# PSUM bank assignment for the interleaved Strassen projection units and the memory key/value projection

A Trainium2 kernel in Tile, reviewed for correctness before it was run.

## The reference

~~~python
import jax, jax.numpy as jnp
from jax import lax
import numpy as np
D_MODEL = 1024
BATCH = 1
SEQ = 1024
DEPTH = 1
CHUNK = 64
MEM_LEN = 256
CONV_DIM = D_MODEL
CONV_WIDTH = 3
SB_HEADS = 16
SB_HEAD_DIM = 64
SB_DIM = SB_HEADS * SB_HEAD_DIM
SB_BLOCK = 128
X_HEADS = 4
X_HEAD_DIM = 256
X_DIM = X_HEADS * X_HEAD_DIM
N_BRANCH = 3
D_FF = 4 * D_MODEL
EPS = 1e-6
IN_SPLITS = [CONV_DIM, CONV_DIM, CONV_DIM, SB_DIM, SB_DIM, SB_DIM, X_DIM, N_BRANCH * D_MODEL]
IN_COLS = int(sum(IN_SPLITS))
kernel_name = "hybrid_conv_stickbreaking_memxattn_block"
def rms_norm(x, g):
    xf = x.astype(jnp.float32)
    y = xf * lax.rsqrt(jnp.mean(xf * xf, axis=-1, keepdims=True) + EPS)
    return (y * g.astype(jnp.float32)).astype(x.dtype)
def causal_depthwise_conv(u, w):
    c = u.shape[-1]
    return lax.conv_general_dilated(
        u, w.astype(u.dtype)[:, None, :], window_strides=(1,),
        padding=[(CONV_WIDTH - 1, 0)],
        dimension_numbers=("NWC", "WIO", "NWC"),
        feature_group_count=c)
def stick_breaking_attention(q, k, v):
    seq = q.shape[2]
    scale = q.shape[-1] ** -0.5
    outs = []
    for start in range(0, seq, SB_BLOCK):
        end = start + SB_BLOCK
        qb = q[:, :, start:end]
        kb = k[:, :, :end]
        vb = v[:, :, :end]
        z = jnp.einsum("bhqd,bhkd->bhqk", qb, kb).astype(jnp.float32) * scale
        t_idx = start + jnp.arange(SB_BLOCK)[:, None]
        s_idx = jnp.arange(end)[None, :]
        past = s_idx < t_idx
        log_beta = jax.nn.log_sigmoid(z)
        log_1mb = jnp.where(past, jax.nn.log_sigmoid(-z), 0.0)
        between = lax.cumsum(log_1mb, axis=3, reverse=True) - log_1mb
        a = jnp.where(past, jnp.exp(log_beta + between), 0.0)
        outs.append(jnp.einsum("bhqk,bhkd->bhqd", a.astype(vb.dtype), vb))
    return jnp.concatenate(outs, axis=2)
def memory_cross_attention(xq, mem_n, w_mem_kv, q_norm_g, k_norm_g):
    b, s, _ = xq.shape
    m = mem_n.shape[1]
    q = xq.reshape(b, s, X_HEADS, X_HEAD_DIM)
    kv = mem_n @ w_mem_kv
    k, v = jnp.split(kv, 2, axis=-1)
    k = k.reshape(b, m, X_HEADS, X_HEAD_DIM)
    v = v.reshape(b, m, X_HEADS, X_HEAD_DIM)
    q = rms_norm(q, q_norm_g)
    k = rms_norm(k, k_norm_g)
    scores = jnp.einsum("bqhd,bkhd->bhqk", q, k).astype(jnp.float32) * (X_HEAD_DIM ** -0.5)
    p = jax.nn.softmax(scores, axis=-1).astype(v.dtype)
    o = jnp.einsum("bhqk,bkhd->bqhd", p, v)
    return o.reshape(b, s, X_DIM)
def setup_inputs(seed: int = 0) -> dict:
    key = jax.random.key(seed)
    ks = jax.random.split(key, 20)
    f32 = jnp.float32
    def nrm(k, shape, fan_in):
        return jax.random.normal(k, shape, f32) * (fan_in ** -0.5)
    def gain(k, shape):
        return 1.0 + 0.02 * jax.random.normal(k, shape, f32)
    L = DEPTH
    return {
        "x": jax.random.normal(ks[0], (BATCH, SEQ, D_MODEL), f32),
        "mem": jax.random.normal(ks[1], (BATCH, MEM_LEN, D_MODEL), f32),
        "g_mix": gain(ks[2], (L, D_MODEL)),
        "g_mem": gain(ks[3], (L, D_MODEL)),
        "w_in": nrm(ks[4], (L, D_MODEL, IN_COLS), D_MODEL),
        "conv_w": nrm(ks[5], (L, CONV_WIDTH, CONV_DIM), CONV_WIDTH),
        "w_conv_out": nrm(ks[6], (L, CONV_DIM, D_MODEL), CONV_DIM),
        "w_sb_out": nrm(ks[7], (L, SB_DIM, D_MODEL), SB_DIM),
        "q_norm_g": gain(ks[8], (L, X_HEAD_DIM)),
        "k_norm_g": gain(ks[9], (L, X_HEAD_DIM)),
        "w_mem_kv": nrm(ks[10], (L, D_MODEL, 2 * X_DIM), D_MODEL),
        "w_x_out": nrm(ks[11], (L, X_DIM, D_MODEL), X_DIM),
        "w_out": nrm(ks[12], (L, D_MODEL, D_MODEL), D_MODEL),
        "g_mlp": gain(ks[13], (L, D_MODEL)),
        "w_up": nrm(ks[14], (L, D_MODEL, D_FF), D_MODEL),
        "w_down": nrm(ks[15], (L, D_FF, D_MODEL), D_FF),
    }
def reference(x, mem, g_mix, g_mem, w_in, conv_w, w_conv_out, w_sb_out, q_norm_g,
              k_norm_g, w_mem_kv, w_x_out, w_out, g_mlp, w_up, w_down):
    b, s, d = x.shape
    split_idx = list(np.cumsum(IN_SPLITS)[:-1])
    for l in range(DEPTH):
        h = rms_norm(x, g_mix[l])
        proj = h @ w_in[l]
        c_h, c_b, c_c, sq, sk, sv, xq, gate_pre = jnp.split(proj, split_idx, axis=-1)
        y_conv = (c_b * causal_depthwise_conv(c_c * c_h, conv_w[l])) @ w_conv_out[l]
        to_heads = lambda t: t.reshape(b, s, SB_HEADS, SB_HEAD_DIM).transpose(0, 2, 1, 3)
        o_sb = stick_breaking_attention(to_heads(sq), to_heads(sk), to_heads(sv))
        y_sb = o_sb.transpose(0, 2, 1, 3).reshape(b, s, SB_DIM) @ w_sb_out[l]
        mem_n = rms_norm(mem, g_mem[l])
        y_x = memory_cross_attention(xq, mem_n, w_mem_kv[l], q_norm_g[l], k_norm_g[l]) @ w_x_out[l]
        gates = jax.nn.sigmoid(gate_pre.astype(jnp.float32)).astype(x.dtype)
        gates = gates.reshape(b, s, N_BRANCH, d)
        merged = gates[:, :, 0] * y_conv + gates[:, :, 1] * y_sb + gates[:, :, 2] * y_x
        x = x + merged @ w_out[l]
        h2 = rms_norm(x, g_mlp[l])
        x = x + jnp.square(jax.nn.relu(h2 @ w_up[l])) @ w_down[l]
    return x
_drawn_inputs = setup_inputs
def setup_inputs(seed=0):
    import zlib
    import numpy as np
    out = dict(_drawn_inputs(seed))
    spreads = {}
    factors = {'g_mix': 2.896, 'g_mem': 8.0, 'q_norm_g': 8.0, 'k_norm_g': 8.0, 'g_mlp': 12.154}
    for name, (base, spread) in spreads.items():
        noise = np.random.default_rng([zlib.crc32(name.encode()), seed]).standard_normal(out[name].shape)
        drawn = base * np.exp(spread * noise) if base else spread * noise
        out[name] = __import__('jax').numpy.asarray(drawn.astype(out[name].dtype))
    for name, factor in factors.items():
        out[name] = (out[name] * factor).astype(out[name].dtype)
    return out
~~~

## The kernel before

This version deadlocked:

~~~text
DeadlockException: Deadlock detected!
Tile d_199_1036 (needed by I-1037, InstMatmult from kernel.py::154) is waiting for a slot of tag 'd' of pool 'ps_d' (bufs=3); all of that tag's slots are held by d_138_700, d_156_819, d_182_965.
Tile raw_221_1196 (needed by I-1197, InstDMACopy from kernel.py::61) is waiting for a slot of tag 'raw' of pool 'rawp' (bufs=4); all of that tag's slots are held by raw_159_837, raw_160_839, raw_192_1009, raw_193_1011.
If the tiles on a line above must be live at the same time, raise bufs= for their tag or give some of them another tag.
  line 1072, in kernel: with tile.TileContext(nc) as tc:
~~~

Parts that the change does not touch are left out, as marked.

~~~python
from contextlib import ExitStack
import numpy as np
import concourse.bass as bass
import concourse.tile as tile
from concourse import mybir
from concourse.masks import make_identity
from concourse._compat import with_exitstack
F32 = mybir.dt.float32
F32R = mybir.dt.float32r
AF = mybir.ActivationFunctionType
ALU = mybir.AluOpType
AX = mybir.AxisListType
P = 128
T = 1024
D = 1024
M = 256
KT = D // P
NPAIR = 8
NXH = 4
NM = M // P
FF = 4096
NQ = 4
EPS = 1e-6
C_CONV, C_GMIX, C_GMEM, C_GMLP, C_GQ, C_GK, C_N = 0, 24, 32, 40, 48, 50, 52
CT_H, CT_B, CT_C, CT_Q, CT_K, CT_XQ, CT_G = 0, 8, 16, 24, 32, 48, 56
N_PAGES = 40
# ... lines 27 to 29 left out
def block_kernel(ctx, tc, x, mem, small, w_in, w_v, w_kv, w_co, w_so, w_xo, w_out, w_up, w_dn, out):
    nc = tc.nc
    const = ctx.enter_context(tc.tile_pool(name="const", bufs=1))
    rawp = ctx.enter_context(tc.tile_pool(name="rawp", bufs=4))
    whlp = ctx.enter_context(tc.tile_pool(name="whlp", bufs=3))
    pgp = ctx.enter_context(tc.tile_pool(name="pgp", bufs=N_PAGES))
    stp = ctx.enter_context(tc.tile_pool(name="stp", bufs=8))
    hpp = ctx.enter_context(tc.tile_pool(name="hpp", bufs=3))
    ps_d = ctx.enter_context(tc.tile_pool(name="ps_d", bufs=3, space=bass.MemoryType.PSUM))
    ps_z = ctx.enter_context(tc.tile_pool(name="ps_z", bufs=2, space=bass.MemoryType.PSUM))
    ps_t = ctx.enter_context(tc.tile_pool(name="ps_t", bufs=2, space=bass.MemoryType.PSUM))
    ps_o = ctx.enter_context(tc.tile_pool(name="ps_o", bufs=1, space=bass.MemoryType.PSUM))
    dram = ctx.enter_context(tc.tile_pool(name="dram", bufs=1, space=bass.MemoryType.DRAM))
# ... lines 43 to 46 left out
    def page(dt=F32R, shape=(P, 1024)):
        return pgp.tile(list(shape), dt, tag="pg", name=nm("pg"))
    def stat(n):
        return stp.tile([P, n], F32, tag=f"st{n}", name=nm("st"))
    def pd():
        return ps_d.tile([P, 512], F32, tag="d", name=nm("d"))
    def pz():
        return ps_z.tile([P, 512], F32, tag="z", name=nm("z"))
    def pt():
        return ps_t.tile([P, 512], F32, tag="t", name=nm("t"))
    def po():
        return ps_o.tile([P, 512], F32, tag="o", name=nm("o"))
    def load(src):
        raw = rawp.tile([P, 1024], F32, tag="raw", name=nm("raw"))
# ... lines 61 to 68 left out
            tc.keep_in_program_order(b)
    def halves(raw, paged=False):
        if paged:
            hl = (page(), page())
        else:
            w = whlp.tile([P, 2, 1024], F32R, tag="whl", name=nm("whl"))
            hl = (w[:, 0, :], w[:, 1, :])
        split_w(raw, hl)
        return hl
    def unit(src, paged=False):
        return halves(load(src), paged)
    def split(src, hi, lo, scale=None):
        if scale is None:
            nc.scalar.copy(hi, src)
            nc.vector.tensor_tensor(out=lo, in0=src, in1=f32v(hi), op=ALU.subtract)
        else:
            nc.scalar.activation(hi, src, AF.Copy, scale=scale)
            nc.vector.scalar_tensor_tensor(
                out=lo, in0=src, scalar=scale, in1=f32v(hi), op0=ALU.mult, op1=ALU.subtract
            )
    def mm3(ps, pairs):
        n = len(pairs)
        for i, ((ah, al), (bh, bl)) in enumerate(pairs):
            nc.tensor.matmul(ps, lhsT=ah, rhs=bh, start=i == 0, stop=False)
            nc.tensor.matmul(ps, lhsT=ah, rhs=bl, start=False, stop=False)
            nc.tensor.matmul(ps, lhsT=al, rhs=bh, start=False, stop=i == n - 1)
    def cut(hl, a, b):
        return (hl[0][:, a:b], hl[1][:, a:b])
    ident = const.tile([P, P], F32, name="ident")
    make_identity(nc, ident)
    sm = const.tile([P, C_N], F32, name="sm")
    nc.sync.dma_start(out=sm, in_=small)
    mhalf = const.tile([P, 8], F32, name="mhalf")
    nc.vector.memset(mhalf, -0.5)
    ones = const.tile([P, 1], F32, name="ones")
    nc.vector.memset(ones, 1.0)
    zero = const.tile([P, 1], F32, name="zero")
    nc.vector.memset(zero, 0.0)
    def rstd(ss, n, dim):
        a = stat(n)
        nc.vector.tensor_scalar(
            out=a, in0=ss, scalar1=1.0 / dim, scalar2=EPS, op0=ALU.mult, op1=ALU.add
        )
        r = stat(n)
        nc.gpsimd.tensor_tensor(out=r, in0=a, in1=mhalf[:, 0:n], op=ALU.pow)
        return r
    def normed(src):
        ss = stat(1)
        xn = page(F32)
        nc.scalar.activation(xn, src, AF.Square, accum_out=ss)
        r = rstd(ss, 1, D)
        nc.vector.tensor_scalar_mul(xn, src, r)
        return xn
    def load_rows(src, r0, n):
        tiles = []
        for i in range(n):
            t = page(F32)
            nc.sync.dma_start(out=t, in_=src[r0 + i * P : r0 + (i + 1) * P, :])
            tiles.append(t)
        return tiles
    def norm_transpose(rows, dst, gcol):
        n = len(rows) * P
        for k in range(KT):
            tp = pt()
            for i, r in enumerate(rows):
                nc.tensor.transpose(tp[:, i * P : (i + 1) * P], r[:, k * P : (k + 1) * P], ident)
            hi, lo = dst(k)
            split(tp[:, 0:n], hi, lo, scale=sm[:, gcol + k : gcol + k + 1])
            yield
    def run(gen):
        for _ in gen:
            pass
    def chain(*gens):
        for g in gens:
            yield from g
    def fill(gen, n):
        for _ in range(n):
            next(gen, None)
    def weave(a, b, n=1):
        for _ in a:
            fill(b, n)
        run(b)
    def mm3_steps(ps, pairs, cuts=2):
        n = len(pairs)
        for i, ((ah, al), (bh, bl)) in enumerate(pairs):
            nc.tensor.matmul(ps, lhsT=ah, rhs=bh, start=i == 0, stop=False)
            nc.tensor.matmul(ps, lhsT=ah, rhs=bl, start=False, stop=False)
            nc.tensor.matmul(ps, lhsT=al, rhs=bh, start=False, stop=i == n - 1)
            if (i + 1) % (n // cuts) == 0:
                yield
    def project_steps(w, th, done, cuts=2):
        ps = pd()
        yield from mm3_steps(
            ps, [(cut(w, k * P, (k + 1) * P), hx(k, th)) for k in range(KT)], cuts
        )
        done(ps)
    def project(w, th):
        got = []
        for _ in project_steps(w, th, got.append):
            pass
        return got[0]
    order = tc.keep_in_program_order
    def vec(out, a, op, b):
        order(nc.vector.tensor_tensor(out=out, in0=a, in1=b, op=op))
    def act(out, in_, f=AF.Copy, **kw):
        order(nc.scalar.activation(out, in_, f, **kw))
    def flat(t):
        return t.rearrange("p a b -> p (a b)")
    def pair(dt=F32):
        return page(dt, (P, 2, 512))
    owed = []
    def settle():
        while owed:
            lo, src, hi = owed.pop(0)
            vec(lo, src, ALU.subtract, f32v(hi))
    def split_o(src, hi, lo):
        act(hi, src)
        settle()
        owed.append((lo, src, hi))
    def split_pair(t):
        hi, lo = pair(F32R), pair(F32R)
        split_o(flat(t), flat(hi), flat(lo))
        return [(hi[:, j, :], lo[:, j, :]) for j in range(2)]
    def whl_pair(src):
        w = whlp.tile([P, 2, 1024], F32R, tag="whl", name=nm("whl"))
        split_o(src, w[:, 0, :], w[:, 1, :])
        return [cut((w[:, 0, :], w[:, 1, :]), j * 512, j * 512 + 512) for j in range(2)]
    def chain_mm(ps, a, b, first=False, last=False):
        n = len(a)
        settle()
        for i, ((ah, al), (bh, bl)) in enumerate(zip(a, b)):
            go = dict(skip_group_check=not first)
            m_ = nc.tensor.matmul(ps, lhsT=ah, rhs=bh, start=first and i == 0, stop=False, **go)
            if i == 0:
                order(m_)
            nc.tensor.matmul(ps, lhsT=ah, rhs=bl, start=False, stop=False, **go)
            nc.tensor.matmul(ps, lhsT=al, rhs=bh, start=False, stop=i == n - 1, **go)
    class Seconds:
        def __init__(self, gcol, keep=None):
            self.gcol, self.keep = gcol, keep
            self.h = {n: [None] * 4 for n in ("11", "21", "12", "22", "t1", "t2", "t3", "t4")}
            self.raw, self.new, self.p22 = [None] * 4, [None] * 4, None
        def tile(self, rows, k, dst):
            tp = pt()
            for i, r in enumerate(rows):
                nc.tensor.transpose(tp[:, i * P : (i + 1) * P], r[:, k * P : (k + 1) * P], ident)
            nc.scalar.activation(dst, tp, AF.Copy, scale=sm[:, self.gcol + k : self.gcol + k + 1])
        def first(self, rows):
            for kk in range(4):
                raw = self.raw[kk] = pair()
                for j in range(2):
                    self.tile(rows, kk + 4 * j, raw[:, j, :])
                    yield
                hi, lo = pair(F32R), pair(F32R)
                split(flat(raw), flat(hi), flat(lo))
                self.h["11"][kk], self.h["21"][kk] = ((hi[:, j, :], lo[:, j, :]) for j in range(2))
        def second_a(self, rows, kk):
            r0, r1, ta = self.raw[kk], pair(), pair()
            for j in range(2):
                self.tile(rows, kk + 4 * j, r1[:, j, :])
            if self.keep:
                nc.gpsimd.dma_start(out=self.keep[kk // 2][:, kk % 2, :], in_=r1[:, 0, :])
            vec(ta[:, 0, :], r1[:, 0, :], ALU.subtract, r0[:, 0, :])
            vec(ta[:, 1, :], r1[:, 1, :], ALU.subtract, ta[:, 0, :])
            self.h["t1"][kk], self.h["t2"][kk] = split_pair(ta)
            vec(r0[:, 0, :], r1[:, 1, :], ALU.subtract, r1[:, 0, :])
            vec(r0[:, 1, :], r0[:, 1, :], ALU.subtract, ta[:, 1, :])
            self.new[kk] = r1
        def second_b(self, kk):
            self.h["t3"][kk], self.h["t4"][kk] = split_pair(self.raw[kk])
            if kk % 2 == 0:
                self.p22 = pair(F32R), pair(F32R)
            j = kk % 2
            self.h["22"][kk] = tuple(t_[:, j, :] for t_ in self.p22)
            split_o(self.new[kk][:, 1, :], *self.h["22"][kk])
    def col4(w):
        return [cut(w, kk * P, kk * P + P) for kk in range(4)]
    class Unit:
        def __init__(self, s1, s2, sec):
            self.s1_, self.s2_, self.h = s1, s2, sec.h
        def load(self):
            self.r1 = load(self.s1_)
            self.r2 = load(self.s2_)
        def w1(self):
            self.a11, self.a12 = whl_pair(self.r1)
        def w2(self):
            self.sa = pair()
            a21, a22 = self.r2[:, 0:512], self.r2[:, 512:1024]
            vec(self.sa[:, 1, :], a21, ALU.add, a22)
            vec(self.sa[:, 0, :], self.sa[:, 1, :], ALU.subtract, self.r1[:, 0:512])
            self.s2, self.s1 = whl_pair(flat(self.sa))
        def w3(self):
            sb = pair()
            vec(sb[:, 0, :], self.r1[:, 0:512], ALU.subtract, self.r2[:, 0:512])
            vec(sb[:, 1, :], self.r1[:, 512:1024], ALU.subtract, self.sa[:, 0, :])
            self.s3, self.s4 = whl_pair(flat(sb))
        def w4(self):
            w = pair(F32R)
            self.a22 = (w[:, 0, :], w[:, 1, :])
            split_o(self.r2[:, 512:1024], *self.a22)
        def half(self):
            return hpp.tile([P, 512], F32, tag="hp", name=nm("xh"))
        def p1(self):
            self.a, self.x0 = pd(), self.half()
            chain_mm(self.a, col4(self.a11), self.h["11"], first=True)
            act(self.x0, self.a)
        def p2(self):
            c = pz()
            chain_mm(c, col4(self.a12), self.h["21"], first=True, last=True)
            vec(self.dst(0, 0), c, ALU.add, self.x0)
            self.post(0, 0)
        def p6(self):
            chain_mm(self.a, col4(self.s2), self.h["t2"])
            self.xu = pair()
            act(self.xu[:, 0, :], self.a)
        def p5(self):
            self.c = pz()
            chain_mm(self.c, col4(self.s1), self.h["t1"], first=True)
            act(self.xu[:, 1, :], self.c)
        def p7(self):
            chain_mm(self.a, col4(self.s3), self.h["t3"])
            vec(self.dst(1, 1), self.a, ALU.add, self.xu[:, 1, :])
            self.post(1, 1)
        def p3(self):
            chain_mm(self.c, col4(self.s4), self.h["22"], last=True)
            vec(self.dst(0, 1), self.c, ALU.add, self.xu[:, 0, :])
            self.post(0, 1)
        def p4(self):
            chain_mm(self.a, col4(self.a22), self.h["t4"], last=True)
            self.direct(self.a)
        tiles = None
        def dst(self, i, j):
            if self.tiles is None:
                self.tiles = [None, None]
            if self.tiles[i] is None:
                self.tiles[i] = pair()
            return self.tiles[i][:, j, :]
        def post(self, i, j):
            pass
        def direct(self, a):
            act(self.dst(1, 0), a)
        def fin(self):
            pass
    def drive(U, hooks, late=None):
        NU = len(U)
        pairs = [(1, u) for u in range(4)] + [(2, 0), (2, 1), (3, 0), (3, 1)]
        for u in range(2, NU):
            pairs += [(k, u) for k in ((1, 2, 3) if u >= 4 else (2, 3))]
        def prep(n):
            if n < len(pairs):
                k, u = pairs[n]
                getattr(U[u], f"w{k}")()
        def hook(n, i):
            hooks.get((n, i), lambda: None)()
        for u in range(4):
            U[u].r1 = load(U[u].s1_)
        for n in range(2):
            prep(n)
        hook(-1, 0)
        done = None
        for n, (k, u) in enumerate(pairs):
            un = U[u]
            first, second = ((un.p1, un.p2), (un.p6, un.p5), (un.p7, un.p3))[k - 1]
            final = n == len(pairs) - 1
            if final and late:
                late(0)
            first()
            prep(n + 2)
            if n == 1:
                U[0].load()
            if n + 1 < len(pairs) and pairs[n + 1][0] == 3:
                v = pairs[n + 1][1]
                U[v].w4()
                if v + 2 < NU:
                    U[v + 2].load()
            hook(n, 0)
            if n == 2:
                U[1].load()
            if final and late:
                late(1)
            second()
            if done:
                done.fin()
                done = None
            hook(n, 1)
            if k == 3:
                if final and late:
                    late(2)
                un.p4()
                done = un
        done.fin()
    q_scr = [[dram.tile([P, 1024], F32, name=f"qscr_{h}_{d2}") for d2 in range(2)] for h in range(NXH)]
    u_scr = [dram.tile([P, 1024], F32, name=f"uscr_{c}") for c in range(KT)]
    kv_scr = [[dram.tile([P, 1024], F32, name=f"kvscr_{n}_{i}") for i in range(NM)] for n in range(2)]
    h12_scr = [dram.tile([P, 2, 512], F32, name=f"h12scr_{i}") for i in range(2)]
    sec_h = Seconds(C_GMIX, h12_scr)
    def hx(k, th):
        return sec_h.h[("11", "12", "21", "22")[2 * (k // 4) + th]][k % 4]
    kv_w = {}
    def kv_load(cg):
        kv_w[cg] = [load(w_kv[cg, kp]) for kp in range(2)]
    def kv_split(cg):
        kv_w[cg] = [halves(r, kp == 1) for kp, r in enumerate(kv_w[cg])]
    def kv(cg):
        us = kv_w.pop(cg)
        to = kn if cg < 4 else vr
        for i in range(NM):
            ps = pd()[:, 0:256]
            yield from mm3_steps(
                ps,
                [
                    (cut(mem_t[k], i * P, (i + 1) * P), cut(us[k // 4], (k % 4) * 256, (k % 4) * 256 + 256))
                    for k in range(KT)
                ],
                4,
            )
            c0 = (cg % 4) * 256
            nc.scalar.copy(to[i][:, c0 : c0 + 256], ps)
    def k_norm(i):
        ss = stat(4)
        junk = page(F32)
        for h in range(NXH):
            nc.scalar.activation(
                junk[:, h * 256 : h * 256 + 256],
                kn[i][:, h * 256 : h * 256 + 256],
                AF.Square,
                accum_out=ss[:, h : h + 1],
            )
        r = rstd(ss, 4, 256)
        for h in range(NXH):
            nc.vector.tensor_scalar_mul(
                kn[i][:, h * 256 : h * 256 + 256], kn[i][:, h * 256 : h * 256 + 256], r[:, h : h + 1]
            )
        nc.gpsimd.dma_start(out=kv_scr[0][i], in_=kn[i])
    mrows = load_rows(mem, 0, NM)
    kv_load(0)
    kv_load(1)
    xrows = load_rows(x, 0, 4)
    mts = [normed(t) for t in mrows]
    mnt = [(page(), page()) for _ in range(2)]
    mem_t = [cut(mnt[k // 4], (k % 4) * M, (k % 4 + 1) * M) for k in range(KT)]
    kv_split(0)
    run(norm_transpose(mts, lambda k: mem_t[k], C_GMEM))
    kv_split(1)
    kv_load(2)
    kn = [page(F32) for _ in range(NM)]
    run(kv(0))
    rows0 = [normed(t) for t in xrows]
    kv_load(3)
    run(kv(1))
    xrows = load_rows(x, 512, 4)
    kv_split(2)
    weave(sec_h.first(rows0), kv(2))
    kv_split(3)
    kv_load(4)
    rows1 = [normed(t) for t in xrows]
    run(kv(3))
    for i in range(NM):
        k_norm(i)
    del kn
    vr = [page(F32) for _ in range(NM)]
    kv_split(4)
    run(kv(4))
    def kv_late(cg):
        kv_split(cg)
        if cg + 1 < 8:
            kv_load(cg + 1)
        run(kv(cg))
        if cg == 7:
            for i in range(NM):
                nc.gpsimd.dma_start(out=kv_scr[1][i], in_=vr[i])
            pin[0] = False
    class QUnit(Unit):
        def __init__(self, h):
            super().__init__(w_in[CT_XQ + 2 * h], w_in[CT_XQ + 2 * h + 1], sec_h)
            self.to = q_scr[h]
        def fin(self):
            for i in range(2):
                nc.gpsimd.dma_start(out=self.to[i], in_=flat(self.tiles[i]))
    def tap(c, j):
        return sm[:, C_CONV + 3 * c + j : C_CONV + 3 * c + j + 1]
    def taps(c, prod, cv, act, stt):
        act(cv, prod, AF.Copy, scale=tap(c, 2))
        for j in (1, 2):
            stt(
                out=cv[:, j:1024],
                in0=prod[:, 0 : 1024 - j],
                scalar=tap(c, 2 - j),
                in1=cv[:, j:1024],
                op0=ALU.mult,
                op1=ALU.add,
            )
    class HUnit(Unit):
        def __init__(self, c):
            super().__init__(w_in[CT_H + c], w_in[CT_H + c + 1], sec_h)
    class CUnit(Unit):
        def __init__(self, c, hu):
            super().__init__(w_in[CT_C + c], w_in[CT_C + c + 1], sec_h)
            self.c0, self.hu = c, hu
        def fin(self):
            self.cv = []
            for i in range(2):
                prod = flat(self.tiles[i])
                vec(prod, prod, ALU.mult, flat(self.hu.tiles[i]))
                cv = flat(self.hu.tiles[i])
                taps(self.c0 + i, prod, cv, act, lambda **kw: order(nc.vector.scalar_tensor_tensor(**kw)))
                self.cv.append(cv)
            self.tiles = self.hu.tiles = None
    class BUnit(Unit):
        def __init__(self, c, cu):
            super().__init__(w_in[CT_B + c], w_in[CT_B + c + 1], sec_h)
            self.c0, self.cu = c, cu
        def fin(self):
            for i in range(2):
                b = flat(self.tiles[i])
                vec(b, b, ALU.mult, self.cu.cv[i])
                nc.gpsimd.dma_start(out=u_scr[self.c0 + i], in_=b)
            self.cu.cv = self.tiles = None
    units = [QUnit(h) for h in range(NXH)]
    for c in range(2, KT, 2):
        hu = HUnit(c)
        cu = CUnit(c, hu)
        units += [hu, cu, BUnit(c, cu)]
    def a_(kk, cg=None):
        def go():
            sec_h.second_a(rows1, kk)
            if cg:
                kv_late(cg)
        return go
    def b_(sec, kk):
        return lambda: sec.second_b(kk)
    hooks = {(-1, 0): lambda: kv_load(5), (0, 1): a_(0, 5), (1, 0): a_(1), (1, 1): a_(2, 6), (2, 0): a_(3), (2, 1): lambda: kv_late(7)}
    hooks.update({(4 + kk // 2, kk % 2): b_(sec_h, kk) for kk in range(4)})
    drive(units, hooks)
    h12 = [load(t.rearrange("p a b -> p (a b)")) for t in h12_scr]
    kn = [page(F32) for _ in range(NM)]
    for i in range(NM):
        nc.sync.dma_start(out=kn[i], in_=kv_scr[0][i])
    for kk in range(4):
        if kk % 2 == 0:
            p12 = pair(F32R), pair(F32R)
        j = kk % 2
        sec_h.h["12"][kk] = tuple(t_[:, j, :] for t_ in p12)
        split_o(h12[kk // 2][:, j * 512 : j * 512 + 512], *sec_h.h["12"][kk])
    o_scr = [
        [dram.tile([P, 1024], F32, name=f"oscr_{b}_{k}") for k in range(KT)] for b in range(2)
    ]
    g_scr = [
        [dram.tile([P, 1024], F32, name=f"gscr_{b}_{k}") for k in range(KT)] for b in range(3)
    ]
    v_scr = [dram.tile([P, 4, 1024], F32, name=f"vscr_{c}") for c in range(2)]
    kx_t = [(page(), page()) for _ in range(2)]
    def kx(h, d2):
        dt_ = 2 * h + d2
        return cut(kx_t[dt_ // 4], (dt_ % 4) * M, (dt_ % 4 + 1) * M)
    def k_transpose():
        for dp in range(4):
            tp = pt()
            for d2 in range(2):
                for i in range(NM):
                    nc.tensor.transpose(
                        tp[:, d2 * M + i * P : d2 * M + (i + 1) * P],
                        kn[i][:, (2 * dp + d2) * P : (2 * dp + d2 + 1) * P],
                        ident,
                    )
            yield
            for d2 in range(2):
                hi, lo = kx(dp, d2)
                split(tp[:, d2 * M : d2 * M + M], hi, lo, scale=sm[:, C_GK + d2 : C_GK + d2 + 1])
            yield
    def xq_load(h):
        return {"raw": [load(q_scr[h][d2]) for d2 in range(2)]}
    def xq_split(st):
        st["q"] = [(page(), page()) for _ in range(2)]
        sq = [page(F32) for _ in range(2)]
        for d2 in range(2):
            raw = st["raw"][d2]
            nc.scalar.activation(sq[d2], raw, AF.Square)
            split(raw, *st["q"][d2], scale=sm[:, C_GQ + d2 : C_GQ + d2 + 1])
        nc.gpsimd.tensor_tensor(out=sq[0], in0=sq[0], in1=sq[1], op=ALU.add)
        st["sq"] = sq[0]
    def xq_scale(st):
        sq = st["sq"]
        pss = pt()
        for t in range(8):
            nc.tensor.matmul(
                pss[:, t : t + 1], lhsT=sq[:, t * P : (t + 1) * P], rhs=ones, start=True, stop=True
            )
        r = rstd(pss[:, 0:8], 8, 256)
        st["sc"], st["nsc"] = stat(8), stat(8)
        nc.vector.tensor_scalar_mul(st["sc"], r, 1.0 / 16.0)
        nc.vector.tensor_scalar_mul(st["nsc"], r, -1.0 / 16.0)
    def x_scores(h, st, th):
        q, sc, nsc = st["q"], st["sc"], st["nsc"]
        p = page(F32, (P, 4, M))
        for tp2 in range(2):
            ps = pz()
            for t2 in range(2):
                t = 4 * th + 2 * tp2 + t2
                mm3(
                    ps[:, t2 * M : t2 * M + M],
                    [(cut(q[d2], t * P, (t + 1) * P), kx(h, d2)) for d2 in range(2)],
                )
            t0 = 4 * th + 2 * tp2
            mx = stat(2)
            nc.vector.reduce_max(mx, ps.rearrange("p (a m) -> p a m", a=2), axis=AX.X)
            nb = stat(2)
            nc.vector.tensor_tensor(out=nb, in0=mx, in1=nsc[:, t0 : t0 + 2], op=ALU.mult)
# ... lines 577 to 599 left out
    def x_values(h, th, pT):
        for d2 in range(2):
            ps = pd()
            c0 = h * 256 + d2 * P
            mm3(ps, [(cut(vx[i], c0, c0 + P), cut(pT, i * 512, i * 512 + 512)) for i in range(NM)])
            ob = hpp.tile([P, 512], F32, tag="hp", name=nm("ox"))
            nc.scalar.copy(ob, ps)
            nc.gpsimd.dma_start(out=o_scr[1][2 * h + d2][:, th * 512 : th * 512 + 512], in_=ob)
    def v_steps():
        us = [unit(w_v[0, kp], True) for kp in range(4)]
        for cg in range(2):
            un = []
            for j in range(8):
                if cg == 0 and j >= 4:
                    un.append(unit(w_v[1, j - 4], True))
                ps = pd()
                yield from mm3_steps(
                    ps,
# ... lines 618 to 625 left out
                vv = hpp.tile([P, 512], F32, tag="hp", name=nm("vv"))
# ... lines 627 to 631 left out
    A, B = slice(0, 64), slice(64, 128)
# ... lines 633 to 666 left out
    ROWS = ((A, B), (B, A))
    def sb_weights(st, hd, i):
        q, kh, kl = st["q"][hd], st["k"][hd], st["kl"][hd]
        W = (i + 1) * P
        be, eo = page(F32), page(F32)
        ts_ = slice(i * P, (i + 1) * P)
        for c in range(1 + (i >= 4)):
            w = W if i < 4 else W // 2
            cs = slice(w * c, w * c + w)
            z = pz()
            nc.tensor.matmul(z[:, 0:w], lhsT=q[:, ts_], rhs=kh[:, cs], start=True, stop=False)
            nc.tensor.matmul(z[:, 0:w], lhsT=q[:, ts_], rhs=kl[:, cs], start=False, stop=True)
# ... lines 679 to 710 left out
    def sb_values(st, hd, g, aT):
        rows, other = ROWS[hd]
        ops = po()
        halves_ = ops.rearrange("p (h t) -> p h t", h=2)
        for j in range(2 * g + 2):
# ... lines 716 to 724 left out
        tmp = hpp.tile([P, 512], F32, tag="hp", name=nm("tmp"))
# ... lines 726 to 806 left out
    for p in range(NPAIR):
# ... lines 808 to 820 left out
        for hd in range(2):
            aT = {}
            for i in range(8):
# ... lines 824 to 836 left out
                goal = nfill * seen // total
                half = (goal - used + 1) // 2
                fill(more, half)
                todo.sort(key=lambda e: e[0])
                flush(0)
                fill(more, goal - used - half)
                used = goal
                step[0] += 1
# ... lines 845 to 859 left out
    for b, wsrc in ((0, w_co), (1, w_so), (2, w_xo)):
        ob, ob_next = ob_next, []
        for d in range(KT):
# ... lines 863 to 870 left out
            for th in range(2):
                s = slice(th * 512, th * 512 + 512)
                ps = pd()
                mm3(ps, [(cut(w, k * P, (k + 1) * P), cut(ob[k], th * 512, th * 512 + 512)) for k in range(KT)])
                if b == 0:
# ... lines 876 to 886 left out
    x_scr = [dram.tile([P, 1024], F32, name=f"xscr_{t}") for t in range(8)]
    f_scr = {
        (n, q): dram.tile([P, 4, 512], F32, name=f"fscr_{n}_{q}")
# ... lines 890 to 892 left out
    for ch in range(2):
# ... lines 894 to 896 left out
        for t in range(8):
            th, i = t // 4, t % 4
            if ch == 0:
                acc[t] = page(F32)
                nc.sync.dma_start(out=acc[t], in_=x[t * P : (t + 1) * P, :])
            ps = pd()
            steps = mm3_steps(
                ps,
# ... lines 905 to 921 left out
    class FUnit(Unit):
# ... lines 923 to 933 left out
        def fin(self):
# ... lines 935 to 943 left out
            self.put("12", fb[:, 0, :])
            s4 = self.half()
            vec(s4, fb[:, 0, :], ALU.subtract, fc[:, 1, :])
            self.put("s4", s4)
# ... lines 948 to 954 left out
    NAMES = ("11", "s1", "s2", "s4", "s3", "12", "22")
    TO = ((0, 0), (4, 1), (0, 1), (0, 1), (4, 1), (0, 0), (4, 0))
    PARTS = 7 * NQ
# ... lines 958 to 1006 left out
    for n in range(PARTS):
# ... lines 1008 to 1010 left out
        if j == 0:
            banks_a = [pd(), pd(), pd(), po()]
        if j in (1, 5):
            banks_c = [pz(), pz(), pt(), pt()]
        banks = banks_a if j in (0, 2, 4, 6) else banks_c
        t0, dh = TO[j]
# ... lines 1017 to 1059 left out
def kernel(**inputs):
# ... lines 1061 to 1064 left out
    for name, v in _layout(inputs).items():
        v = np.ascontiguousarray(v)
        arrays[f"in_{name}"] = v
        args.append(
            nc.dram_tensor(f"in_{name}", v.shape, mybir.dt.from_np(v.dtype), kind="ExternalInput").ap()
        )
    args.append(nc.dram_tensor("out_0", (T, D), F32, kind="ExternalOutput").ap())
# ... lines 1072 to 1076 left out
~~~

## The change

The driver opens the first product of four projection units before it finishes any of them, so four accumulators are live at once, while tag `d` has three banks. The change gives the fourth unit the single bank of tag `o`, which is idle during both projection phases. It also moves the key/value projection, part of which runs inside the driver's hooks, from tag `d` to tag `z`. The `z` tiles in that stretch are all short-lived.

~~~diff
--- before.py
+++ after.py
@@ -265,12 +265,13 @@
         def w4(self):
             w = pair(F32R)
             self.a22 = (w[:, 0, :], w[:, 1, :])
             split_o(self.r2[:, 512:1024], *self.a22)
+        bank = staticmethod(pd)
         def half(self):
             return hpp.tile([P, 512], F32, tag="hp", name=nm("xh"))
         def p1(self):
-            self.a, self.x0 = pd(), self.half()
+            self.a, self.x0 = self.bank(), self.half()
             chain_mm(self.a, col4(self.a11), self.h["11"], first=True)
             act(self.x0, self.a)
         def p2(self):
             c = pz()
@@ -324,8 +325,9 @@
             U[u].r1 = load(U[u].s1_)
         for n in range(2):
             prep(n)
         hook(-1, 0)
+        U[3].bank = po
         done = None
         for n, (k, u) in enumerate(pairs):
             un = U[u]
             first, second = ((un.p1, un.p2), (un.p6, un.p5), (un.p7, un.p3))[k - 1]
@@ -372,9 +374,9 @@
     def kv(cg):
         us = kv_w.pop(cg)
         to = kn if cg < 4 else vr
         for i in range(NM):
-            ps = pd()[:, 0:256]
+            ps = pz()[:, 0:256]
             yield from mm3_steps(
                 ps,
                 [
                     (cut(mem_t[k], i * P, (i + 1) * P), cut(us[k // 4], (k % 4) * 256, (k % 4) * 256 + 256))
~~~

## The check

The check is the build for the chip, then a run in the instruction-level simulator with its race detector on. The run must end, and the outputs must be finite and agree with the reference within bounds. The ways it can end:

A. it passes
B. a data race: two accesses to the same memory (SBUF, PSUM or DRAM) that nothing orders, a PSUM bank conflict among them
C. a semaphore race: a wait that different increments can meet, or an increment or clear that is not ordered with a wait and can change what the wait sees
D. deadlock or hang: instructions wait on each other for ever, whether the build finds the cycle, the simulator stops, or the run times out
E. NaN or inf turns up in an output or on the way
F. wrong values: finite, but they differ from the reference by more than the check allows
G. a read of memory that was never written or still holds another tile's data, or an access out of bounds
H. the build refuses the kernel: no space, an operand or instruction that the hardware rules do not allow, or a check of the builder such as low-precision accumulation
I. the chip stops the program with an error

## The review, before the run

**Tag `d` (3 banks), the old deadlock.** The counter in the tile names identifies the holders. `d_138`, `d_156` and `d_182` are `self.a` of units 0, 1 and 2. `d_199` is the first bank of `kv(7)`, run by hook `(2, 1)`. Each `self.a` lives from `p1` to `p4`. The pairs run `(1,0)…(1,3),(2,0),(2,1),(3,0),(3,1),(2,2)…`, so unit 0 frees its bank only at n=6. Moving `kv` alone would leave unit 3 as a fourth holder at n=3. Moving unit 3 alone would leave `kv(7)` stuck. Both are moved, so `d` peaks at three. Units 0, 1, 2 and 3 release at n=6, 7, 9 and 11, and unit 4 opens at n=12.

**Tag `o` (1 bank).** `U[3].bank = po` is set on the instance before any `p1`, so `self.bank()` calls `po()` without `self`. `bank = staticmethod(pd)` serves the other units. Other visible users are `sb_values`, between the two projection phases, and `banks_a = [pd(), pd(), pd(), po()]`, after the second. Neither overlaps unit 3's n=3 to n=11. The tile is `[P, 512]` F32, one whole bank.

**Tag `z` (2 banks).** Code order is `c` of unit 0, two of `kv(5)`, `c` of unit 1, two of `kv(6)`, `c` of unit 2, two of `kv(7)`, `c` of unit 3, then `self.c` of units 0 and 1. Every tile before `self.c` is read by one `vec` or one `nc.scalar.copy` and then freed. Both banks are held only from `p5` at n=5 to `p3` at n=6. The hooks there are `second_b`, which takes no PSUM. The earlier `kv(0)` to `kv(4)` compete with no other `z` user.

**Accumulation bits.** The Trainium skill's PSUM page says a starting matmul clears written-bits over its whole bank in the quadrants it writes. Each open accumulator owns a full bank. No foreign `start=True` can therefore land between `p1` and `p6`, `p7` or `p4`. `p1` sets the bits on all 512 columns, so the later `start=False` chains add.

**Tag `raw` (4).** `raw_221` is `U[2].load()` at n=5. Its holders are `r1` and `r2` of units 0 and 1, freed by `w3` and `w4`, so that line followed from the first stall. `U[1].load()` at n=2 precedes the `kv_split(7)` that frees its slots. The old report shows `raw_192` and `raw_193` already placed, so that order resolves.

**Tag `whl` (3).** Each new tile finds one of the three released. For example, `U[1].w2` at n=3 takes `kv(7)`'s slot, and `U[0].w3` at n=4 takes unit 3's `w1` slot.

**Pages (40).** The driver starts with 22 live. The count is about 36 at `kv_split(7)`. By n=5 the resident operands are 28: `11/21` 8, `t1/t2` 8, `t3/t4` 8, `22` 4. At n=6 there are four first tiles, two `xu`, two `w4`, one `sa` and one second tile, for a peak of 38. `U[0].fin` at n=7 brings it down.

**Tag `hp` (3).** `x0` lives from `p1` to `p2`, one at a time.

**Operand timing.** `t1/t2` are finished by hook `(2, 0)` and used at n=4. `t3/t4/22` are finished by hook `(5, 1)` and used at n=6. Owed low parts are written by `settle()` at the head of `chain_mm`.

**Numerics.** The products and signs follow Winograd's form: `r0[:, 1]` holds B21 − T2, so `p4` adds. The change moves banks only. `kv` still writes columns 0:256 with one start and one stop.

**Safe in a line each.** PSUM totals 3+2+2+1 = 8 banks, as before. Tile orders every access to the moved tiles. No dtype or operand rule changes.

**Least trust.** The second `drive`, over `FUnit`, deserves the least. Its hooks, `late` and part of `FUnit` are not shown. An extra `pd` or `pz` tile, or three extra pages at n=6, would stall it. The visible `fin` needs few temporaries, and that phase has no `kv` work. The old build traced the whole kernel before scheduling it, so missing operands would have surfaced there.

A 83%, B 2%, C 1%, D 8%, E 0.5%, F 3%, G 1%, H 1%, I 0.5%

Forecast: A

## The result

The version read memory that it had not written, or went out of bounds.

~~~text
RuntimeError: Attempt to read data for sbuf tensor pg_393_2620 (id: 324) accessed memory that's potentially conflicting with
  - pg_147_751 (line 48, id: 127)
~~~

## The repair

A later version passed the same check. Against the failing version:

~~~diff
--- before.py
+++ after.py
@@ -506,18 +506,19 @@
     kn = [page(F32) for _ in range(NM)]
     for i in range(NM):
         nc.sync.dma_start(out=kn[i], in_=kv_scr[0][i])
     for kk in range(4):
         if kk % 2 == 0:
             p12 = pair(F32R), pair(F32R)
         j = kk % 2
         sec_h.h["12"][kk] = tuple(t_[:, j, :] for t_ in p12)
         split_o(h12[kk // 2][:, j * 512 : j * 512 + 512], *sec_h.h["12"][kk])
+    settle()
     o_scr = [
         [dram.tile([P, 1024], F32, name=f"oscr_{b}_{k}") for k in range(KT)] for b in range(2)
     ]
     g_scr = [
         [dram.tile([P, 1024], F32, name=f"gscr_{b}_{k}") for k in range(KT)] for b in range(3)
     ]
     v_scr = [dram.tile([P, 4, 1024], F32, name=f"vscr_{c}") for c in range(2)]
     kx_t = [(page(), page()) for _ in range(2)]
     def kx(h, d2):
~~~

## Why

The fault is a deferred write that is never flushed before its reader. `split_o` writes the high part at once, flushes older entries, and then queues its own low part:

`act(hi, src)` / `settle()` / `owed.append((lo, src, hi))`

After any `split_o`, one entry is therefore always outstanding. Inside `drive` this is harmless, because `chain_mm` calls `settle()` before its first matmul.

After the first `drive` returns, the "12" operands are rebuilt:

`split_o(h12[kk // 2][:, j * 512 : j * 512 + 512], *sec_h.h["12"][kk])`

`owed` is empty when this loop starts, since the last `p4` went through `chain_mm`. The loop queues four low parts. The calls for kk = 1, 2 and 3 flush those of kk = 0, 1 and 2. The low part of kk = 3 stays queued.

That low part is the second half, columns 512 to 1023, of the second page in `p12 = pair(F32R), pair(F32R)` made at kk = 2. The first half of the page was written when kk = 3 flushed kk = 2.

The printed readers of "12" do not settle. `hx(3, 1)` computes index 2*(3 // 4) + 1 = 1 and returns `sec_h.h["12"][3]`. `project_steps` hands it to `mm3_steps`, whose second matmul reads `rhs=bl`. The only printed `settle()` calls are in `split_o` and `chain_mm`, and no printed line between this loop and `FUnit` calls either. Code order there is thus read first, any write later. Tile can order that write after the read but cannot supply the missing value.

The names in the message agree. Counting one `nm` call per tile from `d_138` (unit 0's `p1`) reproduces `d_156`, `raw_159`, `raw_160`, `d_182`, `raw_192`, `raw_193`, `d_199` and `raw_221` from the deadlock report. The bank change keeps one name per bank, so the count still holds.

From 138 the drive takes 248 names: 193 for 13 units, 24 for four `second_a`, 19 for three `kv_late`, and 12 for four `second_b`. Then `h12` takes 386 and 387, `kn` takes 388 and 389, and the two `p12` pairs take 390 to 393. Number 393 is the low page of kk = 2 and 3.

Number 147 is the high page of `t1`/`t2` for kk = 0, made in hook `(0, 1)`. Its last reader is the last unit's `p5`, so its slot comes free near the end of the drive. The unwritten half of `pg_393` still held the bytes of `pg_147`, and the simulator refused the read.

The repair adds one line, `settle()`, after the loop. It writes the fourth low part from `h12` and the high part before any later code reads it, and Tile then has a real write to order the read after. This cures the fault, and the repaired version passed with no other difference.

The bank moves in the reviewed change have no part in this. The unflushed loop was already in the earlier version, whose deadlock at build time kept it from being simulated. The change did remove that deadlock.

The message does not name the reading instruction. The calls that use "12" after the loop are among the lines left out, so the exact matmul is not settled.

## On a chip

It would do harm, silently: the matmul would take the leftover high part of T2 for kk = 0 as the low part of "12"[3], a full-size value where a small correction belongs, and the later projections that take this operand, for the second token half, would come out wrong. This rests on the code and on the tile count above; nothing shown describes a guard on the chip against reading stale SBUF, and no chip run is shown.

## The review in hindsight

The step that fell short is "Owed low parts are written by `settle()` at the head of `chain_mm`." It holds for the operands that the first `drive` reads, but it does not cover operands read through `hx`. `hx`, `project_steps` and `mm3_steps` were all printed, and none of them settles.

The operand list stopped at `t1/t2` and `t3/t4/22`. The "12" operands, built after the drive with the same `split_o`, were not traced. Four appends against three flushes in that loop would have shown the leftover entry.

The closing argument also failed: "The old build traced the whole kernel before scheduling it, so missing operands would have surfaced there." The page was half written and had a slot, so the build had nothing to refuse. The bytes were only checked in simulation, which the deadlocked version never reached.

The bank and deadlock analysis held up. "Least trust" went to the second `drive`, while the fault lay just after the first one, and G was given 1%.

## What to carry to other kernels

When code defers a write through a queue, count appends against flushes up to the first reader, and check each reader's path for a flush, especially where a loop using the queue ends and another code path takes over. When a change removes a build-time deadlock, review the whole kernel and not just the diff: the deadlocked version was never simulated, so faults already in it may still be untested. A successful build does not show that every part of a tile is written before it is read.
